# A change to a kernel

A Trainium2 kernel in Tile. Each change is traced through the code before it is run; then its result is given, and at the end why.

## The inputs

From the reference program:

~~~python
D_MODEL = 1024
BATCH = 1
SEQ = 1024
DEPTH = 2
MEM_LEN = 256
BRANCH_WIDTH = D_MODEL // 2
N_BRANCH = 3
DA_QK_DIM = 64
DA_V_DIM = 2 * DA_QK_DIM
DA_WIDTH = BRANCH_WIDTH
DA_HEADS = DA_WIDTH // DA_V_DIM
DA_QK_WIDTH = 2 * DA_HEADS * DA_QK_DIM
RW_HEAD = 64
RW_WIDTH = BRANCH_WIDTH
RW_HEADS = RW_WIDTH // RW_HEAD
RW_DECAY_LORA = 64
RW_AAA_LORA = 64
RW_SHIFT_WIDTH = 3 * RW_WIDTH + RW_DECAY_LORA + RW_AAA_LORA
MU_SPLITS = (RW_WIDTH, 2 * RW_WIDTH, 3 * RW_WIDTH, 3 * RW_WIDTH + RW_DECAY_LORA)
CA_HEADS = 4
CA_WIDTH = BRANCH_WIDTH
CA_HEAD_DIM = CA_WIDTH // CA_HEADS
ROPE_THETA = 500000.0
ROPE_FRAC = 4
Q_BLOCK = 128
NORM_EPS = 1e-6
GN_EPS = 64e-5
IN_SIZES = (
    DA_QK_WIDTH, DA_QK_WIDTH, DA_WIDTH, DA_WIDTH,
    RW_WIDTH, RW_WIDTH, RW_WIDTH, RW_DECAY_LORA, RW_AAA_LORA,
    RW_WIDTH,
    CA_WIDTH, CA_WIDTH,
    N_BRANCH * D_MODEL,
)
IN_WIDTH = sum(IN_SIZES)
IN_SPLITS = tuple(sum(IN_SIZES[:i + 1]) for i in range(len(IN_SIZES) - 1))
def setup_inputs(seed: int = 0) -> dict:
    key = jax.random.key(seed)
    ks = jax.random.split(key, 24)
    L = DEPTH
    n = lambda k, shape, s: s * jax.random.normal(k, shape, jnp.float32)
    return {
        'x': n(ks[0], (BATCH, SEQ, D_MODEL), 1.0),
        'mem': n(ks[1], (BATCH, MEM_LEN, D_MODEL), 1.0),
        'norm_g': 1.0 + n(ks[2], (L, D_MODEL), 0.05),
        'mem_norm_g': 1.0 + n(ks[3], (L, D_MODEL), 0.05),
        'w_in': n(ks[4], (L, D_MODEL, IN_WIDTH), D_MODEL ** -0.5),
        'w_mem_kv': n(ks[5], (L, D_MODEL, 2 * CA_WIDTH), D_MODEL ** -0.5),
        'da_q_norm': 1.0 + n(ks[6], (L, DA_QK_DIM), 0.05),
        'da_k_norm': 1.0 + n(ks[7], (L, DA_QK_DIM), 0.05),
        'da_lambda': n(ks[8], (L, 4, DA_QK_DIM), 0.1),
        'da_subln': 1.0 + n(ks[9], (L, DA_V_DIM), 0.05),
        'rw_mu': jax.random.uniform(ks[10], (L, RW_SHIFT_WIDTH), jnp.float32),
        'rw_w0': -3.0 + n(ks[11], (L, RW_WIDTH), 1.0),
        'rw_w_up': n(ks[12], (L, RW_DECAY_LORA, RW_WIDTH), 0.1),
        'rw_a0': n(ks[13], (L, RW_WIDTH), 0.1),
        'rw_a_up': n(ks[14], (L, RW_AAA_LORA, RW_WIDTH), RW_AAA_LORA ** -0.5),
        'rw_k_k': 0.85 + n(ks[15], (L, RW_WIDTH), 0.05),
        'rw_k_a': 1.0 + n(ks[16], (L, RW_WIDTH), 0.05),
        'rw_r_k': n(ks[17], (L, RW_HEADS, RW_HEAD), 0.1),
        'rw_ln_g': 1.0 + n(ks[18], (L, RW_WIDTH), 0.05),
        'rw_ln_b': n(ks[19], (L, RW_WIDTH), 0.02),
        'ca_q_norm': 1.0 + n(ks[20], (L, CA_HEAD_DIM), 0.05),
        'ca_k_norm': 1.0 + n(ks[21], (L, CA_HEAD_DIM), 0.05),
        'w_branch': n(ks[22], (L, N_BRANCH, BRANCH_WIDTH, D_MODEL), BRANCH_WIDTH ** -0.5),
        'w_out': n(ks[23], (L, D_MODEL, D_MODEL), D_MODEL ** -0.5),
    }
def setup_inputs(seed=0):
    import zlib
    import numpy as np
    out = dict(_drawn_inputs(seed))
    spreads = {}
    factors = {'mem_norm_g': 8.0,
     'da_q_norm': 3.146,
     'da_k_norm': 3.028,
     'da_lambda': 3.619,
     'da_subln': 3.262,
     'rw_a0': 3.156,
     'rw_k_k': 3.698,
     'rw_ln_b': 6.058,
     'ca_q_norm': 8.0,
     'ca_k_norm': 8.0}
    for name, (base, spread) in spreads.items():
        noise = np.random.default_rng([zlib.crc32(name.encode()), seed]).standard_normal(out[name].shape)
        drawn = base * np.exp(spread * noise) if base else spread * noise
        out[name] = __import__('jax').numpy.asarray(drawn.astype(out[name].dtype))
    for name, factor in factors.items():
        out[name] = (out[name] * factor).astype(out[name].dtype)
    return out
~~~

## The kernel

This version passes the check below. Parts that the changes do not touch are left out, as marked.

~~~python
import math
from contextlib import ExitStack
from itertools import islice
import numpy as np
import concourse.bass as bass
import concourse.tile as tile
from concourse import mybir
from concourse._compat import with_exitstack
F32 = mybir.dt.float32
F32R = mybir.dt.float32r
BF16 = mybir.dt.bfloat16
I32 = mybir.dt.int32
AF = mybir.ActivationFunctionType
ALU = mybir.AluOpType
AX = mybir.AxisListType
P = 128
S = 1024
D = 1024
DEPTH = 2
NK = D // P
M = 256
NT = S // P
C = 64
EPS = 1e-6
# ... lines 25 to 27 left out
T_DAQ, T_DAK, T_DAV, T_DAZ = 0, 4, 8, 12
# ... lines 29 to 31 left out
_sizes = dict(g=8, mg=8, mu=13, w0=4, a0=4, kk=4, ka=4, rk=4, lg=4, lb=4,
              caq=1, cak=1, daq=1, dak=1, sub=1)
PC, _o = {}, 0
for _k, _n in _sizes.items():
    PC[_k] = (_o, _o + _n)
    _o += _n
NPAR = _o
_csizes = dict(ident=128, bones=128, mask=128)
CC, _o = {}, 0
for _k, _n in _csizes.items():
    CC[_k] = (_o, _o + _n)
    _o += _n
NCON = _o
# ... lines 45 to 51 stand in the diff
def constants():
    c = np.zeros((P, NCON), np.float32)
    def part(name):
        return c[:, CC[name][0]:CC[name][1]]
    part("ident")[:] = np.eye(P)
    blk = np.arange(P) // 64
    part("bones")[:] = blk[:, None] == blk[None, :]
    att = np.zeros((P, 2 * S + P), np.float32)
    s = np.arange(64)[:, None]
    t = np.arange(64)[None, :]
    m = np.concatenate([s <= t, s < t], axis=1)
    part("mask")[:] = np.concatenate([m, m], axis=0)
    att[:, 2 * S:] = np.where(np.arange(P)[:, None] >= np.arange(P)[None, :], 0.0, NEG)
    inv = (np.float32(1.0) / (np.float32(500000.0) ** (np.arange(0, 16, 2, dtype=np.float32) / np.float32(16)))).astype(np.float32)
    ang = (np.arange(S, dtype=np.float32)[None, :] * inv[:, None]).astype(np.float32).astype(np.float64)
    att[:, :S] = 1.0
    for b in (0, 8, 64, 72):
        att[b:b + 8, :S] = np.cos(ang)
        att[b:b + 8, S:2 * S] = np.sin(ang) if b % 64 else -np.sin(ang)
    return c, att
def layout(inp):
# ... lines 73 to 79 left out
    def twice(a):
        return np.concatenate([a, a], axis=1)[:, :, None]
    lam = np.broadcast_to(f["da_lambda"].reshape(L, 1, 256), (L, P, 256))
    par = np.concatenate([
# ... lines 84 to 86 left out
        twice(f["da_q_norm"]), twice(f["da_k_norm"]), f["da_subln"][:, :, None]], axis=2)
# ... lines 88 to 103 left out
def trunk(ctx, tc, io, out, layers=DEPTH, dump=None):
    nc = tc.nc
    PSUM, DRAM = bass.MemoryType.PSUM, bass.MemoryType.DRAM
    cp = ctx.enter_context(tc.tile_pool(name="cp", bufs=1))
    lp = ctx.enter_context(tc.tile_pool(name="lp", bufs=1))
    hp = ctx.enter_context(tc.tile_pool(name="hp", bufs=1))
    wp = ctx.enter_context(tc.tile_pool(name="wp", bufs=2))
    tp = ctx.enter_context(tc.tile_pool(name="tp", bufs=2))
    dp = ctx.enter_context(tc.tile_pool(name="dp", bufs=1, space=DRAM))
    pj = ctx.enter_context(tc.tile_pool(name="pj", bufs=2, space=PSUM))
    pa = ctx.enter_context(tc.tile_pool(name="pa", bufs=2, space=PSUM))
    pu = ctx.enter_context(tc.tile_pool(name="pu", bufs=1, space=PSUM))
    pg = ctx.enter_context(tc.tile_pool(name="pg", bufs=3, space=PSUM))
# ... lines 117 to 135 left out
    def ttv(o, a, b, op, eng=None):
        (eng or nc.vector).tensor_tensor(o, a, b, op=op)
    def stt(o, a, s, b, op0, op1):
        nc.vector.scalar_tensor_tensor(o, a, s, b, op0=op0, op1=op1)
# ... lines 140 to 142 left out
    def rsqrt(o, ms, n, scale, eps, post=1.0, tag="rs"):
        v = tp.tile([P, 16], F32, name="rs_v", tag=tag + "_v")[:, :n]
        t = tp.tile([P, 16], F32, name="rs_t", tag=tag + "_t")[:, :n]
        i = tp.tile([P, 16], I32, name="rs_i", tag=tag + "_i")[:, :n]
        nc.vector.tensor_scalar(v, ms, scale, eps, op0=ALU.mult, op1=ALU.add)
        nc.vector.tensor_scalar(i, v.bitcast(I32), 1, None, op0=ALU.arith_shift_right)
        nc.vector.tensor_scalar(i, i, -1, 0x5F3759DF, op0=ALU.mult, op1=ALU.add)
        y = i.bitcast(F32)
        for k in range(3):
            ttv(t, y, y, ALU.mult)
            stt(t, t, -0.5, v, ALU.mult, ALU.mult)
            if k < 2:
                stt(y, t, 1.5, y, ALU.add, ALU.mult)
            else:
                stt(o, t, 1.5, y, ALU.add, ALU.mult)
        if post != 1.0:
            nc.vector.tensor_scalar(o, o, post, None, op0=ALU.mult)
    def weight(src, eng=None, wp=wp):
        raw = wp.tile([P, 8 * P], F32, name="w_raw", tag="w_raw", bufs=2)
# ... lines 162 to 174 left out
    def half(h):
        return slice(h * 512, h * 512 + 512)
    def project(h, l, j, take, eng=None):
        w = weight(io["w_in"][l, j], eng)
        for hf in range(2):
            ps = pj.tile([P, 512], F32, name="ps_pj", tag="pj")
            product(ps, w, h, NK, slice(0, P), half(hf))
            taken(take, hf, ps)
    later = []
    def taken(take, hf, ps):
        old = later[:]
# ... lines 186 to 189 left out
        for n, then in old:
# ... lines 191 to 195 left out
    def put_off(then, n=1):
        later.append((n, then))
    def in_steps(gen, n=2):
        def then():
            if next(gen, then) is not then:
                put_off(then, n)
        put_off(then)
    def run_later():
        while later:
            later.pop(0)[1]()
    def transpose(o, i):
        nc.tensor.transpose(o, i, ident)
    def token_sums(ps, sq, n, rhs, first=True, last=True):
# ... lines 209 to 212 left out
    def token_sums3(mp, ss, sq, rhs, bufs=2, eng=None):
# ... lines 214 to 217 left out
        def sums(first, ss=ss):
# ... lines 219 to 233 left out
    def pcol(l, name, i=0):
        return par[:, l, PC[name][0] + i:PC[name][0] + i + 1]
    y_d = dp.tile([3, 4, P, S], F32, name="y_d")
    z_d = dp.tile([3, 4, P, S], F32, name="z_d")
# ... lines 238 to 261 left out
        m = lp.tile([P, 13 + 8 + 8 + 4 + 8 + 8], F32, name="misc", tag="misc")
# ... lines 263 to 281 left out
        nc.vector.tensor_scalar(q["sub"], pc("sub"), 1.0 - lam_init, None, op0=ALU.mult)
# ... lines 283 to 288 left out
        nc.vector.tensor_reduce(e2, pr, axis=AX.X, op=ALU.add)
# ... lines 290 to 299 left out
    def memory_norm(kb, mp, mt):
# ... lines 301 to 307 left out
        ss = pg.tile([P, 512], F32, name="ps_ss", tag="g")
# ... lines 309 to 322 left out
    def memory_store(mp, l, kv, r2, gqk):
        for jj in range(2):
            sq = mp.tile([P, 512], F32, name="sq", bufs=2)
            nc.scalar.activation(sq, kv[:, jj * 2:jj * 2 + 2, :].rearrange("p j m -> p (j m)"), AF.Square)
            if jj == 0:
                first = sq
        yield
        ss = pg.tile([P, 512], F32, name="ps_ss", tag="g")
# ... lines 331 to 334 left out
        ttv(rv, ss[:, :8].rearrange("p (j t) -> p j t", t=2), r2[:, 2:4].unsqueeze(1).to_broadcast([P, 4, 2]), ALU.mult)
        rsqrt(r, r, 8, 1.0 / P, EPS)
        ttv(rv, rv, r2[:, 0:2].unsqueeze(1).to_broadcast([P, 4, 2]), ALU.mult)
        yield
        for jj in range(2):
            rb = pg.tile([P, 512], F32, name="ps_rb", tag="g")
            spread(rb, r[:, jj * 4:jj * 4 + 4], 4, 1)
            js = slice(jj * 2, jj * 2 + 2)
            stt(kv[:, js, :].rearrange("p j m -> p (j m)"), kv[:, js, :].rearrange("p j m -> p (j m)"),
                gqk[:, l:l + 1], rb, ALU.mult, ALU.mult)
            yield
        for j in range(4, 8, 2):
            pt = pg.tile([P, 512], F32, name="ps_t", tag="g")
            for t in range(4):
                transpose(pt[:, t * P:(t + 1) * P], kv[:, j + t // 2, (t % 2) * P:(t % 2) * P + P])
            kvt = kv[:, j:j + 2, :].rearrange("p j (t d) -> p j t d", t=2)
            for t in range(2):
                nc.scalar.activation(kvt[:, :, t, :], pt.rearrange("p (j t d) -> p j t d", j=2, t=2)[:, :, t, :], AF.Copy,
                                     scale=r2[:, t:t + 1])
        for j in (0, 4):
            nc.gpsimd.dma_start(kv_d[l, j:j + 4].rearrange("j p m -> p j m"), kv[:, j:j + 4, :])
    def take_silu(n, i):
        def take(hf, ps):
            th = tp.tile([P, 512], F32, name="z_t", tag="tb", bufs=TB)
            nc.scalar.activation(th, ps, AF.Tanh, scale=0.5)
            stt(th, th, 1.0, ps, ALU.add, ALU.mult)
            nc.gpsimd.dma_start(z_d[n, i][:, half(hf)], th)
        return take
    def take_gate(n, d):
        def take(hf, ps):
            tg = tp.tile([P, 512], F32, name="z_t", tag="tb", bufs=TB)
            nc.scalar.activation(tg, ps, AF.Tanh, scale=0.5)
            nc.gpsimd.dma_start(g_d[n, d][:, half(hf)], tg)
        return take
# ... lines 369 to 374 stand in the diff
        def steps(self, h, l):
            ahead = None
            for t, (j, take) in enumerate(self.items):
                w = ahead or weight(io["w_in"][l, j])
                ahead = weight(io["w_in"][l, self.items[t + 1][0]]) if t + 1 < len(self.items) else None
                for hf in range(2):
                    ps = pj.tile([P, 512], F32, name="ps_pj", tag="pj")
                    n = 0
                    for k in range(NK):
                        for a, b in ((0, 0), (0, 1), (1, 0)):
                            nc.tensor.matmul(ps, w[a][:, k, :], h[b][:, k, half(hf)],
                                             start=n == 0, stop=n == 3 * NK - 1)
                            n += 1
# ... lines 388 to 394 stand in the diff
                    next(self.gen)
        def until(self, n):
            while self.done < n:
                next(self.gen)
    def shifted(l, q, mp, mi, hf, ps, carry, o):
        m = mp.tile([P, 513], F32, name="sh_m", bufs=2)
        if hf == 0:
            nc.gpsimd.memset(m[:, 0:1], 0.0)
        else:
            nc.scalar.copy(m[:, 0:1], carry)
        nc.scalar.activation(m[:, 1:513], ps, AF.Identity, scale=pcol(l, "mu", mi))
        if hf == 0:
            nc.scalar.copy(carry, m[:, 512:513])
        stt(o, ps, q["omu"][:, mi:mi + 1], m[:, 0:512], ALU.mult, ALU.add)
    def lora_inputs(l, q, h, ch, mp):
        lw = [ch.tile([P, S], F32R, name=f"lw{i}") for i in range(2)]
        carry = mp.tile([P, 1], F32, name="carry", bufs=4)
        def take(hf, ps):
# ... lines 413 to 415 left out
            for i in range(2):
                a, b = (slice(0, 64), slice(64, 128))[::1 - 2 * i]
                nc.scalar.activation(lw[i][a, half(hf)], raw[a], AF.Copy)
                ttv(lw[i][b, half(hf)], raw[a], lw[i][a, half(hf)].bitcast(F32), ALU.subtract)
        project(h, l, T_LORA, take)
        return lw
    def lora_weights(l, mp):
# ... lines 423 to 426 left out
        for i in range(2):
            a, b = (slice(0, 64), slice(64, 128))[::1 - 2 * i]
            nc.scalar.activation(hi[i][a], raw[a], AF.Copy)
            nc.scalar.activation(hi[i][b], raw[a], AF.Copy)
# ... lines 431 to 433 left out
    def rwkv_project(l, q, h, mp, lora, lw, dc, p):
# ... lines 435 to 437 left out
        def tile(hf, n, shape=(P, 512), bufs=2):
            T[hf][n] = mp.tile(list(shape), F32, name="o_" + n, bufs=bufs)
            return T[hf][n]
# ... lines 441 to 469 left out
        def take_k(hf, ps):
# ... lines 471 to 477 left out
            def then():
                sums(hf == 0)
                rn = mp.tile([P, 8], F32, name="rn", bufs=2)
                nc.vector.tensor_scalar(rn, ss[:, hf * 8:hf * 8 + 8], 2.0, 2e-24, op0=ALU.mult, op1=ALU.max)
                nc.vector.reciprocal(rn, rn)
                b = tp.tile([P, 512], F32, name="spread", tag="ta", bufs=TA)
                nc.scalar.copy(b.rearrange("p (j f) -> p j f", f=C), rn.unsqueeze(2).to_broadcast([P, 8, C]))
                def then2():
                    rb = pg.tile([P, 512], F32, name="ps_rb", tag="g")
                    for j in range(4):
                        transpose(rb[:, j * P:(j + 1) * P], b[:, j * P:(j + 1) * P])
                    di, dd = t["dn"][:, :, 1:65], t["dd"]
                    ra, kb = tile(hf, "ra", (P, 8, P)), tile(hf, "kb", (P, 8, P), 1)
                    stt(ra[:, :, 64:128], c3(k), q["nkk"][:, p:p + 1], dd[:, :, 0:64], ALU.mult, ALU.mult)
                    stt(k, k, pcol(l, "kk", p), rb, ALU.mult, ALU.mult)
                    stt(k, t["ta"], 1.0, k, ALU.add, ALU.mult)
                    ttv(kb[:, :, 0:64], c3(t["kf"]), di, ALU.mult, nc.gpsimd)
                    ttv(kb[:, :, 64:128], c3(k), di, ALU.mult)
                    store(kb_d, kb.rearrange("p c t -> p (c t)"), hf)
                put_off(then2)
# ... lines 498 to 502 left out
        def take_r(hf, ps):
# ... lines 504 to 509 left out
            def then():
                pb = pg.tile([P, 512], F32, name="ps_bo", tag="g")
                nc.tensor.matmul(pb, bones, r, start=True, stop=True)
                ttv(t["v"], pb, t["v"], ALU.mult)
                store(bv_d, t["v"], hf)
            put_off(then)
        carry = {n: mp.tile([P, 1], F32, name="carry_" + n, bufs=2) for n in "kvr"}
        for hf in range(2):
            decay(hf)
        ss = pu.tile([P, 512], F32, name="ps_ss", tag="u")
        for t, take in ((T_RWK, take_k), (T_RWV, take_v), (T_RWR, take_r)):
            project(h, l, t + p, take)
    def rwkv_run(l, ch, dc, sts, fill):
# ... lines 523 to 531 left out
        def scores(x):
            x["sc"] = ch.tile([P, 4, 4, 2, P], F32, name="sc")
            for pr, hd, hc, _ in heads:
                ps = pg.tile([P, 512], F32, name="ps_sc", tag="g")
                for c in range(4):
                    nc.tensor.matmul(ps[:, c * P:(c + 1) * P], x["kb"][hc, pr, c, :], x["ra"][hc, pr, c, :],
                                     start=True, stop=True)
                ttv(x["sc"][:, pr, :, hd, :], ps.rearrange("p (n t) -> p n t", t=P),
                    mask.unsqueeze(1).to_broadcast([P, 4, P]), ALU.mult)
# ... lines 541 to 611 left out
        def chunk(x, a, c, n, yn):
# ... lines 613 to 622 left out
            if n < 15:
                d = pu.tile([P, 512], F32, name="ps_e", tag="u")
                for pr, hd, hc, cols in heads:
                    nc.tensor.matmul(d[hc, pr * 64:pr * 64 + 64], kn[:, pr, c, hc], vu[:, pr, c, hc], start=pr == 0, stop=True,
                                     skip_group_check=True)
# ... lines 628 to 638 left out
            for pr, hd, hc, cols in heads:
                nc.tensor.matmul(a[0:64, cols], sc[:, pr, c, hd, 0:64], vu[:, pr, c, hc], start=False, stop=True,
                                 skip_group_check=True)
# ... lines 642 to 654 left out
        def finish(yn, qt):
            for du in range(2):
                both = slice(du * 2, du * 2 + 2)
                zs = ch.tile([P, 2, 256], F32, name="rzs", bufs=2)
                bv = ch.tile([P, 2, 256], F32, name="rbv", bufs=2)
                nc.sync.dma_start(zs, z_d[1, both][:, :, qt * 256:qt * 256 + 256].rearrange("e p t -> p e t"))
                nc.sync.dma_start(bv, bv_d[qt][:, both])
                ps = pg.tile([P, 512], F32, name="ps_y", tag="g")
                for j in range(4):
                    p = du * 2 + j // 2
                    transpose(ps[:, j * P:(j + 1) * P], yn[:, j % 2, p * P:p * P + P])
                y = ch.tile([P, 2, 256], F32, name="ry", bufs=2)
                for e in range(2):
                    nc.scalar.activation(y[:, e, :], ps[:, e * 256:e * 256 + 256], AF.Identity,
                                         scale=pcol(l, "lg", du * 2 + e), bias=pcol(l, "lb", du * 2 + e))
                ttv(y, y, bv, ALU.add)
                ttv(y, y, zs, ALU.mult, nc.gpsimd)
                nc.gpsimd.dma_start(y_d[1, both][:, :, qt * 256:qt * 256 + 256].rearrange("e p t -> p e t"), y)
        x = load(0)
        fill(F_0)
        old = None
        for qt in range(4):
            scores(x)
            by_tokens(x)
            ahead = load(qt + 1) if qt < 3 else None
# ... lines 680 to 695 left out
            old = (yn, qt)
# ... lines 697 to 700 left out
    def cross_queries(mp):
        x = dict(q=mp.tile([P, S], F32, name="cq", bufs=3), es=mp.tile([P, NT], F32, name="ces", bufs=3))
        def take(hf, ps):
# ... lines 704 to 707 left out
            def then():
                if hf == 0:
                    x["ss"] = pu.tile([P, 512], F32, name="ps_ss", tag="u")
                sums(hf == 0, x["ss"][:, hf * 4:])
                if hf == 1:
                    rsqrt(x["es"], x["ss"][:, :NT], NT, 1.0 / P, EPS, post=P ** -0.5)
            put_off(then)
        return x, take
    def cross_run(mp, kT, vm, i, x, fill):
        zs = mp.tile([P, S], F32, name="zs", bufs=1)
        nc.sync.dma_start(zs, z_d[2, i])
        pT = [mp.tile([P, S], F32, name="dwT", bufs=2) for _ in range(2)]
        def scores(t2):
            ps = pg.tile([P, 512], F32, name="ps_c", tag="g")
            for u in range(2):
                t = t2 * 2 + u
                nc.tensor.matmul(ps[:, u * M:u * M + M], x["q"][:, t * P:t * P + P], kT[:, i, :], start=True, stop=True)
            mx = mp.tile([P, 2], F32, name="cmx", bufs=2)
            ls = mp.tile([P, 2], F32, name="cls", bufs=2)
            pv = ps.rearrange("p (u m) -> p u m", u=2)
            nc.vector.tensor_reduce(mx, pv, axis=AX.X, op=ALU.max)
            stt(mx, mx, -1.0, x["es"][:, t2 * 2:t2 * 2 + 2], ALU.mult, ALU.mult)
            e = mp.tile([P, 2, M], F32, name="ce", bufs=3)
            for u in range(2):
                t = t2 * 2 + u
                nc.scalar.activation(e[:, u, :], pv[:, u, :], AF.Exp, scale=x["es"][:, t:t + 1], bias=mx[:, u:u + 1],
                                     accum_out=ls[:, u:u + 1])
            nc.vector.reciprocal(ls, ls)
            for u in range(2):
                nc.vector.tensor_scalar(e[:, u, :], e[:, u, :], ls[:, u:u + 1], None, op0=ALU.mult)
            return e
        def turn(t2, e):
            pt = pa.tile([P, 512], F32, name="ps_t", tag="a")
            for u in range(2):
                for m in range(2):
                    transpose(pt[:, (m * 2 + u) * P:(m * 2 + u + 1) * P], e[:, u, m * P:m * P + P])
            for m in range(2):
                nc.vector.tensor_copy(pT[m][:, t2 * 256:t2 * 256 + 256], pt[:, m * 256:m * 256 + 256])
        ee = []
        for t2 in range(4):
            ee.append(scores(t2))
            fill(C_S)
            if t2:
                turn(t2 - 1, ee[t2 - 1])
                fill(C_T)
        fill(C_E)
        turn(3, ee[3])
        fill(C_E)
        for hf in range(2):
            ps = pg.tile([P, 512], F32, name="ps_o", tag="g")
            for m in range(2):
                nc.tensor.matmul(ps, vm[:, i, m, :], pT[m][:, half(hf)], start=m == 0, stop=m == 1)
# ... lines 760 to 784 stand in the diff
                rsqrt(r, ss[0][:, :16], 16, 1.0 / 64, EPS)
                bs = [spread_by_tokens(r[:, hf * 8:hf * 8 + 8], 4, 2) for hf in range(2)]
                def then():
                    for hf in range(2):
                        rb = pa.tile([P, 512], F32, name="ps_rb", tag="a")
                        for j in range(4):
# ... lines 791 to 800 stand in the diff
                    if hf == 0:
                        ss.append(pu.tile([P, 512], F32, name="ps_ss", tag="u"))
# ... lines 803 to 914 stand in the diff
            if (n, d) in early:
                tg = []
                for hf in range(2):
                    tg.append(tp.tile([P, 512], F32, name="tg", tag="tb" if hf else "ta", bufs=TB if hf else TA))
                    nc.sync.dma_start(tg[hf], g_d[n, d][:, half(hf)])
                return lambda: tg
            return lambda: project_gate(n, d)
        def project_gate(n, d):
            wg = weight(io["w_in"][l, T_GATE + n * 8 + d])
            tg = []
            for hf in range(2):
                ps = pj.tile([P, 512], F32, name="ps_pj", tag="pj")
                product(ps, wg, h, NK, slice(0, P), half(hf))
                tg.append(tp.tile([P, 512], F32, name="tg", tag="tb" if hf else "ta", bufs=TB if hf else TA))
                nc.scalar.activation(tg[hf], ps, AF.Tanh, scale=0.5)
            return tg
        def branch(si):
            if si < len(steps):
                return weight(io["w_branch"][l, steps[si][1], steps[si][2] // 2], wp=mp)
        ahead = [gate(*steps[0])]
        wnext = branch(0)
        for si, (ni, n, d) in enumerate(steps):
            if d == 0:
# ... lines 938 to 944 stand in the diff
                wb, wnext = wnext, branch(si + 2)
            if si + 1 < len(steps):
                ahead.append(gate(*steps[si + 1]))
            for hf, tg in enumerate(ahead.pop(0)()):
                pb = pg.tile([P, 512], F32, name="ps_b", tag="g")
                k3 = 0
                for i in range(4):
                    for a, b in ((0, yh), (0, yl), (1, yh)):
                        nc.tensor.matmul(pb, wb[a][:, i, (d % 2) * P:(d % 2) * P + P], b[i][:, half(hf)],
                                         start=k3 == 0, stop=k3 == 11)
                        k3 += 1
                if ni == 0:
                    stt(mg[:, d, half(hf)], tg, 1.0, pb, ALU.add, ALU.mult)
                else:
                    stt(tg, tg, 1.0, pb, ALU.add, ALU.mult)
                    ttv(mg[:, d, half(hf)], mg[:, d, half(hf)], tg, ALU.add)
    def project_out(l, mp, mg, hnext):
        last = l == layers - 1
        hh, hl = hnext
        for hf in range(2):
            for k in range(NK):
                split(hh[:, k, half(hf)], hl[:, k, half(hf)], mg[:, k, half(hf)], nc.vector)
        for hf in range(2):
            x1 = mp.tile([P, NK, 512], F32, name="x1", bufs=2)
            ss = pg.tile([P, 512], F32, name="ps_ss", tag="g")
            for d in range(NK):
                w = weight(io["w_out"][l, d], nc.vector)
                xo = mp.tile([P, 512], F32, name="xo", bufs=3)
                nc.sync.dma_start(xo, (io["xT"] if l == 0 else x_d)[d][:, half(hf)])
                n = 2 if last and hf == 1 and d == NK - 1 else 1
                for i in range(n):
                    toks = slice(i * 512 // n, (i + 1) * 512 // n)
                    at = slice(hf * 512 + toks.start, hf * 512 + toks.stop)
                    ps = pj.tile([P, 512], F32, name="ps_pj", tag="pj")[:, toks]
                    product(ps, w, hnext, NK, slice(0, P), at)
                    stt(x1[:, d, toks], ps, 0.25, xo[:, toks], ALU.mult, ALU.add)
# ... lines 981 to 996 left out
    class Halves:
        def __init__(self):
            self.t = {}
        def add(self, hf):
            self.t[hf] = hp.tile([P, NK, 512], F32R, name=f"hl{hf}", tag=f"hl{hf}")
# ... lines 1002 to 1007 left out
        for hf in range(2):
# ... lines 1009 to 1011 left out
        for hf in range(2):
# ... lines 1013 to 1016 left out
    def begin(kb):
        xs = [hp.tile([P, NK, 512], F32, name="x_0", tag="hl1")]
# ... lines 1019 to 1021 left out
        with tc.tile_pool(name="mem", bufs=1) as mm, tc.tile_pool(name="x0", bufs=2) as mp:
            with tc.high_priority(), tc.manual_schedule(
                    engines={mybir.EngineType.PE, mybir.EngineType.DVE, mybir.EngineType.Activation}):
                xs.append(mp.tile([P, NK, 512], F32, name="x_1", bufs=1))
                tiles = [(l, j) for l in range(layers) for j in range(8)]
                raws, ws, pss = {}, {}, {}
                def load(s):
                    raws[s] = wp.tile([P, 8 * P], F32, name="w_raw", tag="w_raw", bufs=2) if s % 3 < 2 else                         mp.tile([P, 8 * P], F32, name="m_raw", bufs=1)
# ... lines 1030 to 1044 left out
                def tile_product(s):
                    l, j = tiles[s]
                    w = [t.rearrange("p (k c) -> p k c", k=NK) for t in ws[s]]
                    pss[s] = (pg.tile([P, 512], F32, name="ps_m", tag="g") if s % 2 else
# ... lines 1049 to 1138 left out
                todo[14].append(lambda: rwz.append(weight(io["w_in"][0, T_RWZ], nc.vector)))
# ... lines 1140 to 1144 left out
                rwz.append(weight(io["w_in"][0, T_RWZ + 1], nc.vector))
# ... lines 1146 to 1150 left out
    kb = tc.tile_pool(name="kvb", bufs=1, side="right")
    kvb = kb.__enter__()
    h, store = begin(kvb)
    for l in range(layers):
# ... lines 1155 to 1157 left out
        def gate():
            g = queue.pop(0)
            early.add(g)
            return T_GATE + g[0] * 8 + g[1], take_gate(*g)
        dense = Dense(h, l)
        units = {}
        def lazy(*name):
            return lambda hf, ps: units[name](hf, ps)
        silus = [(T_CAZ + i, take_silu(2, i)) for i in range(4)] + [(T_DAZ + i, take_silu(0, i)) for i in range(4)]
        for i in range(EARLY):
            dense.add(*gate())
            if i % 3 == 0 and i:
                for _ in range(min(2, len(silus))):
                    dense.add(*silus.pop(0))
        assert not silus
        n_ca = []
        for i in range(4):
# ... lines 1175 to 1180 stand in the diff
                nc.gpsimd.memset(st, 0.0)
            dc = sp.tile([P, 4, 16], F32, name="dc")
            with tc.tile_pool(name="rwj", bufs=2) as mp:
                if l:
                    first_silus(h, [weight(io["w_in"][l, T_RWZ + p]) for p in range(2)])
                else:
                    in_steps(step for i in range(layers) for step in store(i))
                lora = lora_weights(l, mp)
                lw = lora_inputs(l, q, h, mp, mp)
                project(h, l, T_RWZ + 2, take_silu(1, 2))
                for p in range(4):
                    rwkv_project(l, q, h, mp, lora, lw, dc, p)
                project(h, l, T_RWZ + 3, take_silu(1, 3))
                run_later()
                if l == 0:
                    kb.__exit__(None, None, None)
            with tc.tile_pool(name="ch", bufs=1) as ch, tc.manual_schedule(engines={mybir.EngineType.PE}):
                dense.limit = n_ca[0] - 1
                rwkv_run(l, ch, dc, sts, dense.fill)
                dense.until(n_ca[0] - 1)
        with tc.tile_pool(name="kvp", bufs=1) as kp, tc.tile_pool(name="cap", bufs=2) as mp, \
                tc.manual_schedule(engines={mybir.EngineType.PE}):
# ... lines 1203 to 1207 left out
            for i in range(2):
                x, units["c", i] = cross_queries(mp)
                us.append(x)
                dense.until(n_ca[i])
            for i in range(4):
                if i < 2:
                    x, units["c", i + 2] = cross_queries(mp)
                    us.append(x)
                dense.limit = n_ca[i + 2]
# ... lines 1217 to 1223 stand in the diff
            nc.sync.dma_start(neg, io["att"][:, 2 * S:])
            identb = mp.tile([P, P], BF16, name="identb", bufs=1)
# ... lines 1226 to 1253 stand in the diff
                merge(l, h, mp, mg, early)
            if dump is not None and l == layers - 1:
                dump(nc, y_d=y_d, z_d=z_d, mg=mg)
            hn = new_h()
            with tc.tile_pool(name="oup", bufs=1) as mp:
                project_out(l, mp, mg, hn)
            h = hn
def kernel(**inputs):
    import concourse.bacc as _bacc
    from concourse.bass_utils import run_bass_kernel_spmd as _run
    nc = _bacc.Bacc("TRN2", target_bir_lowering=False, num_devices=1)
    arrays, io = {}, {}
    for name, a in layout(inputs).items():
        arrays[f"in_{name}_dram"] = a
        io[name] = nc.dram_tensor(f"in_{name}_dram", a.shape, F32, kind="ExternalInput").ap()
    out = nc.dram_tensor("out_0_dram", (NK, P, S), F32, kind="ExternalOutput").ap()
# ... lines 1270 to 1272 left out
    return np.ascontiguousarray(r.results[0]["out_0_dram"].reshape(D, S).T)[None]
~~~

## The check

Each version is built for the chip and then run in the instruction-level simulator with its race detector on. The run must end, and the outputs must be finite and agree with the reference within bounds. A version can fail by a data race, a semaphore race, a deadlock, NaN or inf, wrong values, a read of memory that it has not written, or a refusal by the build. The simulator fills memory that was never written with NaN and refuses most reads of bytes that still belong to an earlier tile. Tile gives a tile its slot at its first write; tiles of one tag take their slots in the order in which the code first writes them, while other ready work may be reordered; a deadlock over slots is found when the kernel is built.

## Change 1, to the kernel above

~~~diff
--- before.py
+++ after.py
@@ -45,7 +45,8 @@
 F_0, F_INV, F_H, F_U, F_S, F_END = 40, 147, (18, 8), 7, 6, 60
 EARLY = 15
 C_S, C_T, C_E = 7, 3, 6
-FD = (0, 1, 1, 1)
+D_A, D_B, D_C, D_T = (4, 5, 5, 6, 6, 6, 7, 7), (0, 0, 0, 0, 6, 6, 6, 6), (12, 12, 12, 11, 5, 5, 5, 5), (14, 14)
+L_SUM, L_RB, L_ROPE, L_V = 16, 20, 24, 8
 STEPS = [(n, d) for n in (1, 2, 0) for d in range(NK)]
 TA, TB = 2, 2
 ORDER = [s for s in STEPS[::2] + STEPS[1::2] if s[1]]
@@ -369,6 +370,7 @@
     class Dense:
         def __init__(self, h, l):
             self.items, self.done, self.limit, self.gen = [], 0, 0, self.steps(h, l)
+            self.n, self.due = 0, []
         def add(self, j, take):
             self.items.append((j, take))
             return len(self.items)
@@ -388,7 +390,16 @@
                             if n == 3 * NK:
                                 taken(take, hf, ps)
                                 self.done = t + hf
+                            self.n += 1
+                            while self.due and self.due[0][0] <= self.n:
+                                self.due.pop(0)[1]()
                             yield
+        def after(self, n, then):
+            self.due.append((self.n + n, then))
+            self.due.sort(key=lambda d: d[0])
+        def flush(self):
+            while self.due:
+                self.due.pop(0)[1]()
         def fill(self, n):
             for _ in range(n):
                 if self.done < self.limit:
@@ -760,25 +771,35 @@
             y = mp.tile([P, 512], F32, name="cy", bufs=2)
             ttv(y, ps, zs[:, half(hf)], ALU.mult)
             nc.gpsimd.dma_start(y_d[2, i][:, half(hf)], y)
-    def diff_prepare(l, q, mp, rope):
+    def diff_prepare(l, q, mp, rope, after):
         cos, sin, rot = rope
-        x = dict(es=mp.tile([P, NT, 2], F32, name="des", bufs=2), k=mp.tile([P, S], F32, name="dk", bufs=1),
-                 q=mp.tile([P, S], F32, name="dq", bufs=1), v=mp.tile([P, NT, P], F32, name="dv", bufs=2))
+        x = {}
+        shapes = dict(es=([P, NT, 2], 2), k=([P, S], 1), q=([P, S], 1), v=([P, NT, P], 3))
+        def tile(n):
+            if n not in x:
+                x[n] = mp.tile(shapes[n][0], F32, name="d" + n, bufs=shapes[n][1])
+            return x[n]
         def rotate(n):
             g = x[n]
             for c in (0, 64):
-                nc.sync.dma_start(rot[n][c:c + 8, :], g[c + 8:c + 16, :])
-                nc.sync.dma_start(rot[n][c + 8:c + 16, :], g[c:c + 8, :])
+                nc.sync.dma_start(rot[c:c + 8, :], g[c + 8:c + 16, :])
+                nc.sync.dma_start(rot[c + 8:c + 16, :], g[c:c + 8, :])
+            sns = []
             for hf in range(2):
-                sn = mp.tile([P, 512], F32, name="dsn", bufs=2)
-                ttv(sn, rot[n][:, half(hf)], sin[:, half(hf)], ALU.mult, nc.gpsimd)
-                ttv(g[:, half(hf)], g[:, half(hf)], cos[:, half(hf)], ALU.mult)
-                ttv(g[:, half(hf)], g[:, half(hf)], sn, ALU.add)
+                sns.append(mp.tile([P, 512], F32, name="dsn", bufs=2))
+                ttv(sns[hf], rot[:, half(hf)], sin[:, half(hf)], ALU.mult, nc.gpsimd)
+            def then():
+                for hf in range(2):
+                    ttv(g[:, half(hf)], g[:, half(hf)], cos[:, half(hf)], ALU.mult)
+                for hf in range(2):
+                    ttv(g[:, half(hf)], g[:, half(hf)], sns[hf], ALU.add)
+            after(L_ROPE, then)
         def taker(n):
-            g, ss = x[n], []
+            ss = []
             def rest():
+                g = x[n]
                 if n == "q":
-                    rsqrt(x["es"].rearrange("p t c -> p (t c)"), ss[0][:, :16], 16, 1.0 / 64, EPS, post=0.125)
+                    rsqrt(tile("es").rearrange("p t c -> p (t c)"), ss[0][:, :16], 16, 1.0 / 64, EPS, post=0.125)
                     rotate(n)
                     return
                 r = mp.tile([P, 16], F32, name="dkr", bufs=2)
@@ -791,10 +812,10 @@
                             transpose(rb[:, j * P:(j + 1) * P], bs[hf][:, j * P:(j + 1) * P])
                         ttv(g[:, half(hf)], g[:, half(hf)], rb, ALU.mult)
                     rotate(n)
-                put_off(then)
+                after(L_RB, then)
             def take(hf, ps):
                 sq = mp.tile([P, 512], F32, name="sq", bufs=2)
-                nc.scalar.activation(g[:, half(hf)], ps, AF.Identity, scale=pcol(l, "da" + n))
+                nc.scalar.activation(tile(n)[:, half(hf)], ps, AF.Identity, scale=pcol(l, "da" + n))
                 nc.scalar.activation(sq, ps, AF.Square)
                 sums = token_sums3(mp, None, sq, hindb)
                 def then():
@@ -803,112 +824,143 @@
                     sums(hf == 0, ss[0][:, hf * 8:])
                     if hf == 1:
                         rest()
-                put_off(then)
+                after(L_SUM, then)
             return take
         def take_v(hf, ps):
-            vt = mp.tile([P, 512], F32, name="dsn", bufs=2)
+            vt = mp.tile([P, 512], F32, name="dvt", bufs=1)
             nc.scalar.copy(vt, ps)
             def then():
                 pt = pa.tile([P, 512], F32, name="ps_t", tag="a")
                 for j in range(4):
                     transpose(pt[:, j * P:j * P + P], vt[:, j * P:j * P + P])
-                nc.scalar.copy(x["v"][:, hf * 4:hf * 4 + 4, :].rearrange("p t d -> p (t d)"), pt)
-            put_off(then)
+                nc.scalar.copy(tile("v")[:, hf * 4:hf * 4 + 4, :].rearrange("p t d -> p (t d)"), pt)
+            after(L_V, then)
         return x, dict(k=taker("k"), q=taker("q"), v=take_v)
-    def diff_run(l, q, te, mp, identb, negb, kl, i, x, beside):
-        qk, v, es = x, x["v"], x["es"]
-        zs = te.tile([P, S], F32, name="zs", bufs=1)
-        nc.sync.dma_start(zs, z_d[0, i])
+    def diff_split(mp, kl, x):
         qs = [mp.tile([P, S], F32R, name="dqs", bufs=2) for _ in range(2)]
         kh = [mp.tile([P, S], F32R, name="dkh", bufs=2) for _ in range(2)]
+        x["s"] = qs, kh
         rows = (slice(0, 64), slice(64, 128))
         for hf in range(2):
             hs = half(hf)
             for c in range(2):
+                a = rows[c]
+                nc.scalar.activation(qs[c][a, hs], x["q"][a, hs], AF.Copy)
+                nc.scalar.activation(kh[c][a, hs], x["k"][a, hs], AF.Copy)
+            for c in range(2):
                 a, b = rows[c], rows[1 - c]
-                nc.scalar.activation(qs[c][a, hs], qk["q"][a, hs], AF.Copy)
-                ttv(qs[c][b, hs], qk["q"][a, hs], qs[c][a, hs].bitcast(F32), ALU.subtract)
-                nc.scalar.activation(kh[c][a, hs], qk["k"][a, hs], AF.Copy)
-                nc.scalar.activation(kh[c][b, hs], qk["k"][a, hs], AF.Copy)
-                ttv(kl[c][a, hs], qk["k"][a, hs], kh[c][a, hs].bitcast(F32), ALU.subtract)
-        ov = te.tile([P, NT, P], F32, name="dov", bufs=1)
-        oss = te.tile([P, NT], F32, name="doss", bufs=2)
-        def scores(t):
+                ttv(qs[c][b, hs], x["q"][a, hs], qs[c][a, hs].bitcast(F32), ALU.subtract)
+                ttv(kl[c][a, hs], x["k"][a, hs], kh[c][a, hs].bitcast(F32), ALU.subtract)
+                nc.scalar.activation(kh[c][b, hs], x["k"][a, hs], AF.Copy)
+            yield
+    def diff_run(l, q, te, mp, identb, negb, kl, i, x, fill, tail, ahead):
+        (qs, kh), v, es = x["s"], x["v"], x["es"]
+        own = {}
+        def scores(t, c, ps1, upto):
             nk = (t + 1) * P
-            nb = 1 if nk <= 512 else 2
-            ee, ll = [], []
-            for c in range(2):
-                mx = mp.tile([P, 2], F32, name="dmx", bufs=4)
-                ls = mp.tile([P, 2], F32, name="dls", bufs=4)
-                pss = []
-                for b in range(nb):
-                    n = min(512, nk - b * 512)
-                    ps = pg.tile([P, 512], F32, name="ps_d", tag="g")
-                    last = b == nb - 1
-                    tok, key = slice(t * P, t * P + P), slice(b * 512, b * 512 + n)
-                    nc.tensor.matmul(ps[:, :n], qs[c][:, tok], kh[c][:, key], start=True, stop=False,
-                                     skip_group_check=True)
-                    nc.tensor.matmul(ps[:, :n], qs[c][:, tok], kl[c][:, key], start=False, stop=not last,
-                                     skip_group_check=True)
-                    if last:
-                        nc.tensor.matmul(ps[:, n - P:n], identb, negb, start=False, stop=True, skip_group_check=True)
-                    nc.vector.tensor_reduce(mx[:, b:b + 1], ps[:, :n], axis=AX.X, op=ALU.max)
-                    pss.append((ps, n))
-                if nb == 2:
-                    ttv(mx[:, 0:1], mx[:, 0:1], mx[:, 1:2], ALU.max)
-                stt(mx[:, 0:1], mx[:, 0:1], -1.0, es[:, t, c:c + 1], ALU.mult, ALU.mult)
-                e = mp.tile([P, S], F32, name="de", bufs=4)
-                for b, (ps, n) in enumerate(pss):
-                    nc.scalar.activation(e[:, b * 512:b * 512 + n], ps[:, :n], AF.Exp, scale=es[:, t, c:c + 1],
-                                         bias=mx[:, 0:1], accum_out=ls[:, b:b + 1])
-                if nb == 2:
+            for b in range(len(ps1), upto):
+                n = min(512, nk - b * 512)
+                ps = pg.tile([P, 512], F32, name="ps_d", tag="g")
+                last = (b + 1) * 512 >= nk
+                tok, key = slice(t * P, t * P + P), slice(b * 512, b * 512 + n)
+                nc.tensor.matmul(ps[:, :n], qs[c][:, tok], kh[c][:, key], start=True, stop=False, skip_group_check=True)
+                nc.tensor.matmul(ps[:, :n], qs[c][:, tok], kl[c][:, key], start=False, stop=not last,
+                                 skip_group_check=True)
+                if last:
+                    nc.tensor.matmul(ps[:, n - P:n], identb, negb, start=False, stop=True, skip_group_check=True)
+                if b == 0:
+                    own["mx", c] = mp.tile([P, 2], F32, name="dmx", bufs=4)
+                nc.vector.tensor_reduce(own["mx", c][:, b:b + 1], ps[:, :n], axis=AX.X, op=ALU.max)
+                ps1.append((ps, n))
+        def exps(t, c, pss):
+            mx, ls = own["mx", c], mp.tile([P, 2], F32, name="dls", bufs=4)
+            if len(pss) == 2:
+                ttv(mx[:, 0:1], mx[:, 0:1], mx[:, 1:2], ALU.max)
+            stt(mx[:, 0:1], mx[:, 0:1], -1.0, es[:, t, c:c + 1], ALU.mult, ALU.mult)
+            e = mp.tile([P, S], F32, name="de", bufs=4)
+            for b, (ps, n) in enumerate(pss):
+                nc.scalar.activation(e[:, b * 512:b * 512 + n], ps[:, :n], AF.Exp, scale=es[:, t, c:c + 1],
+                                     bias=mx[:, 0:1], accum_out=ls[:, b:b + 1])
+            return e, ls
+        def combine(t, ee, ll):
+            nk = (t + 1) * P
+            for ls in ll:
+                if nk > 512:
                     ttv(ls[:, 0:1], ls[:, 0:1], ls[:, 1:2], ALU.add)
-                ee.append(e)
-                ll.append(ls)
-            return ee, ll
-        def finish(t, ee, ll):
-            nk = (t + 1) * P
-            nb = 1 if nk <= 512 else 2
             cf = mp.tile([P, 2], F32, name="dcf", bufs=2)
             nc.vector.reciprocal(cf[:, 0:1], ll[0][:, 0:1])
             nc.vector.reciprocal(cf[:, 1:2], ll[1][:, 0:1])
             stt(cf[:, 1:2], cf[:, 1:2], ll[0][:, 0:1], q["nlam"], ALU.mult, ALU.mult)
             stt(ee[0][:, :nk], ee[1][:, :nk], cf[:, 1:2], ee[0][:, :nk], ALU.mult, ALU.add)
+            return t, ee[0], cf
+        def turn(t, e, cf):
             wT = mp.tile([P, NT, P], F32, name="dwT", bufs=2)
-            for b in range(nb):
+            for b in range(t // 4 + 1):
                 n = min(4, t + 1 - b * 4)
                 pt = pa.tile([P, 512], F32, name="ps_t", tag="a")
                 for j in range(n):
-                    transpose(pt[:, j * P:j * P + P], ee[0][:, (b * 4 + j) * P:(b * 4 + j + 1) * P])
+                    transpose(pt[:, j * P:j * P + P], e[:, (b * 4 + j) * P:(b * 4 + j + 1) * P])
                 dst = wT[:, b * 4:b * 4 + n, :].rearrange("p t k -> p (t k)")
-                if t % 2 == 0:
+                if b == 0:
                     nc.scalar.copy(dst, pt[:, :n * P])
                 else:
                     nc.vector.tensor_copy(dst, pt[:, :n * P])
+            return t, wT, cf
+        def values(t, wT, cf):
+            if t == 0:
+                own["ov"] = te.tile([P, NT, P], F32, name="dov", bufs=1)
+                own["oss"] = te.tile([P, NT], F32, name="doss", bufs=2)
+            ov, oss = own["ov"], own["oss"]
             po = pa.tile([P, 512], F32, name="ps_o", tag="a")
             for j in range(t + 1):
                 nc.tensor.matmul(po[:, :P], wT[:, j, :], v[:, j, :], start=j == 0, stop=j == t)
             nc.scalar.activation(ov[:, t, :], po[:, :P], AF.Identity, scale=cf[:, 0:1])
             jk = mp.tile([P, P], F32, name="djk", bufs=2)
             nc.scalar.activation(jk, ov[:, t, :], AF.Square, accum_out=oss[:, t:t + 1])
-        pend = []
+        old = None
         for t in range(NT):
-            pend.append((t, *scores(t)))
-            if t:
-                finish(*pend.pop(0))
-            if t == 2:
-                run_later()
-        finish(*pend.pop(0))
-        beside()
+            nb = t // 4 + 1
+            com = combine(*old) if old else None
+            p0, p1 = [], []
+            scores(t, 0, p0, nb)
+            e0, l0 = exps(t, 0, p0)
+            fill(D_A[t])
+            scores(t, 1, p1, 1)
+            if nb == 1:
+                e1, l1 = exps(t, 1, p1)
+            tur = turn(*com) if com else None
+            fill(D_B[t])
+            if nb == 2:
+                scores(t, 1, p1, 2)
+                e1, l1 = exps(t, 1, p1)
+            fill(D_C[t])
+            if t == 0 and tail:
+                tail()
+            if tur:
+                values(*tur)
+            old = t, (e0, e1), (l0, l1)
+        com = combine(*old)
+        splits = ahead()
+        next(splits, None)
+        fill(D_T[0])
+        tur = turn(*com)
+        fill(D_T[1])
+        values(*tur)
+        ov, oss = own["ov"], own["oss"]
         rsqrt(oss, oss, NT, 1.0 / P, EPS, tag="ds")
         ttv(ov, ov, oss.unsqueeze(2).to_broadcast([P, NT, P]), ALU.mult)
-        for hf in range(2):
-            pt = pa.tile([P, 512], F32, name="ps_t", tag="a")
-            for j in range(4):
-                transpose(pt[:, j * P:j * P + P], ov[:, hf * 4 + j, :])
-            y = te.tile([P, 512], F32, name="dy", bufs=2)
-            stt(y, pt, q["sub"], zs[:, half(hf)], ALU.mult, ALU.mult)
-            nc.gpsimd.dma_start(y_d[0, i][:, half(hf)], y)
+        next(splits, None)
+        def turning():
+            zs = te.tile([P, S], F32, name="zs", bufs=1)
+            nc.sync.dma_start(zs, z_d[0, i])
+            for hf in range(2):
+                pt = pa.tile([P, 512], F32, name="ps_t", tag="a")
+                for j in range(4):
+                    transpose(pt[:, j * P:j * P + P], ov[:, hf * 4 + j, :])
+                y = te.tile([P, 512], F32, name="dy", bufs=1)
+                stt(y, pt, q["sub"], zs[:, half(hf)], ALU.mult, ALU.mult)
+                nc.gpsimd.dma_start(y_d[0, i][:, half(hf)], y)
+        return turning
     def merge(l, h, mp, mg, early):
         steps = [(ni, n, d) for ni, n in enumerate((1, 2, 0)) for d in range(NK)]
         def gate(ni, n, d):
@@ -938,7 +990,7 @@
                 yh = [mp.tile([P, S], F32R, name="yh", bufs=4) for _ in range(4)]
                 yl = [mp.tile([P, S], F32R, name="yl", bufs=4) for _ in range(4)]
                 for i in range(4):
-                    yr = mp.tile([P, S], F32, name="yr", bufs=2)
+                    yr = mp.tile([P, S], F32, name="yr", bufs=4)
                     nc.sync.dma_start(yr, y_d[n, i])
                     split(yh[i], yl[i], yr, nc.vector)
             if d % 2 == 0:
@@ -1175,6 +1227,12 @@
             n_ca.append(dense.add(T_CAQ + i, lazy("c", i)))
         for i in range(2):
             n_ca.append(dense.add(*gate()))
+        n_da = {}
+        for n, i in [("v", 0), ("k", 0), ("q", 0), ("v", 1)] + [(n, i + (n == "v")) for i in range(1, 4) for n in "kqv"]:
+            if i < 4:
+                n_da[n, i] = dense.add({"v": T_DAV, "k": T_DAK, "q": T_DAQ}[n] + i, lazy(n, i))
+        for i in range(4):
+            n_all = dense.add(*gate())
         with tc.tile_pool(name="st", bufs=1) as sp:
             sts = [(sp.tile([P, 4, P], F32, name=f"st{i}"), sp.tile([P, 4, 64], F32, name=f"sk{i}")) for i in range(2)]
             for st, _ in sts:
@@ -1217,7 +1275,8 @@
                 cross_run(mp, kT, vm, i, us[i], dense.fill)
                 dense.until(n_ca[i + 2])
             run_later()
-        with tc.tile_pool(name="dte", bufs=1) as te, tc.tile_pool(name="atp", bufs=2) as mp:
+        with tc.tile_pool(name="dte", bufs=1) as te, tc.tile_pool(name="atp", bufs=2) as mp, tc.manual_schedule(
+                engines={mybir.EngineType.PE, mybir.EngineType.DVE, mybir.EngineType.Activation}):
             att = mp.tile([P, 2 * S], F32, name="att", bufs=1)
             nc.sync.dma_start(att, io["att"][:, :2 * S])
             neg = tp.tile([P, 512], F32, name="neg", tag="ta", bufs=TA)[:, :P]
@@ -1226,28 +1285,39 @@
             negb = mp.tile([P, P], BF16, name="negb", bufs=1)
             nc.scalar.copy(identb, ident)
             nc.scalar.copy(negb, neg)
-            rot = {n: mp.tile([P, S], F32, name="rot_" + n, bufs=1) for n in "kq"}
-            for n in "kq":
-                nc.gpsimd.memset(rot[n], 0.0)
+            rot = mp.tile([P, S], F32, name="rot", bufs=1)
+            nc.gpsimd.memset(rot, 0.0)
             rope = (att[:, :S], att[:, S:], rot)
             kl = [mp.tile([P, S], F32R, name=f"dkl{c}", bufs=1) for c in range(2)]
             for c, b in enumerate((slice(64, 128), slice(0, 64))):
                 nc.gpsimd.memset(kl[c][b, :].bitcast(F32), 0.0)
-            def prepare_head(i):
-                x, takes = diff_prepare(l, q, mp, rope)
-                for n, tl in (("v", T_DAV), ("k", T_DAK), ("q", T_DAQ)):
-                    project(h, l, tl + i, takes[n])
-                return x
-            def gates(n):
-                for _ in range(n):
-                    project(h, l, *gate())
-            unit = prepare_head(0)
-            gates(1)
-            run_later()
+            xs = []
             for i in range(4):
-                ahead = prepare_head(i + 1) if i < 3 else None
-                diff_run(l, q, te, mp, identb, negb, kl, i, unit, lambda: gates(FD[i]))
-                unit = ahead
+                x, takes = diff_prepare(l, q, mp, rope, dense.after)
+                xs.append(x)
+                for n in takes:
+                    units[n, i] = takes[n]
+            def ahead(i):
+                def splits():
+                    if i < 4:
+                        dense.until(n_da["q", i])
+                        dense.flush()
+                        yield from diff_split(mp, kl, xs[i])
+                return splits
+            dense.limit = n_all
+            dense.until(n_da["q", 0])
+            dense.fill(48)
+            first = ahead(0)()
+            next(first)
+            dense.fill(16)
+            next(first)
+            tail = None
+            for i in range(4):
+                fill = dense.fill if i < 3 else lambda n: dense.fill(int(n * 0.6))
+                tail = diff_run(l, q, te, mp, identb, negb, kl, i, xs[i], fill, tail, ahead(i + 1))
+            dense.until(n_all)
+            dense.flush()
+            tail()
         with tc.tile_pool(name="mgp", bufs=1) as mp1:
             mg = mp1.tile([P, NK, S], F32, name="mg")
             with tc.tile_pool(name="mep", bufs=1) as mp:
~~~

### Trace

1. The hunks in order.
 - Constants: `FD` goes; `D_A..D_T`, `L_SUM`, `L_RB`, `L_ROPE`, `L_V` come.
 - `Dense` gains `n`, `due`, `after` and `flush`. Callbacks now fire between matmuls of the dense stream.
 - `diff_prepare`: tiles `des` (2 slots), `dk` (1), `dq` (1) and `dv` (3) are made lazily. There is one `rot`, the second half of the rotation is delayed, and `dvt` has 1 slot.
 - `diff_split` is new: a generator that writes `dqs`, `dkh` and `kl`, with one yield per half.
 - `diff_run` is split into `scores`, `exps`, `combine`, `turn`, `values` with `fill` between, and it returns `turning`.
 - `merge`: `yr` goes from 2 to 4 slots.
 - Twelve v/k/q items and four gates are added to `dense`.
 - The `atp` block now has manual order on PE, DVE and Activation.
 - The driver loop uses `dense.until`, `fill` and `ahead`.

2. Units of the stream. In `steps`, the `yield` stands inside the `for a, b` loop, so one `next` is one matmul. A half takes 3*8 = 24 and an item 48. `taken(take, hf, ps)` runs with matmul 24 of each half. `self.done = t + hf` gives t+1 after the second half, which equals the count that `add` returned. So `until(n)` stops exactly at the end of item n.

3. Callback order. For k half 0 ending at 24, the sum fires about 16 steps later, and for half 1 (48) at about 64. q half 0 ends at 72 and its sum comes at about 88. Does `ps_ss` in `pu` (one slot) see q's first write before k's `rsqrt`? No: k's `rest` runs at about 64, before 88. The `rb` callback comes at about 84 and the second part of the rotation at about 108. Head 0's q rotation starts at about 112, after k's reads of `rot` were issued. This is ordered.

4. `pg` has three slots. At t=4, `scores(t, 0, p0, 2)` takes two and `exps(t, 0, p0)` reads both. Then `scores(t, 1, p1, 1)` takes one and, after `fill`, `scores(t, 1, p1, 2)` one more. At most two unread scores are open at once, which leaves one slot for other users. The body of `token_sums3` is left out. At t=3, nk=512, `last` is true for b=0 and the width is 512; at t=4, b=1, n=128 and the mask goes to columns 0..127. The indices hold.

5. `pa` has two slots. `turn` writes and copies each `pt` at once, `values` closes its `po` before any fill, and the callbacks write and read together. No callback fires inside those blocks, since they contain no `fill`.

6. Now the one-slot tags. `k=([P, S], 1)` means that head i+1's `dk` takes its slot at its first write, `nc.scalar.activation(tile(n)[:, half(hf)], ps, ...)`. That needs every reader of head i's `dk` to be done. The last readers are in `diff_split`: the Activation copies and the `ttv` into `kl`, half 1 being after the first `yield`. Question: can the stream reach the next head's k, half 0, between the two halves of a split?

7. Item order after q0. The list gives v0 k0 q0 v1, then k1 q1 v2, k2 q2 v3, k3 q3 (`v`,4 is dropped). Count positions from the end of q0:
 - v1 is 1..48, k1 49..96, q1 97..144, v2 145..192, k2 193..240.
 - k1's half 0 take runs at 72, k2's at 216.

 Starting position: the cross block ends with `dense.limit = n_ca[i + 2]` and `until(n_ca[i + 2])`, i=3, so the stream stands before v0. `dense.until(n_da["q", 0])` then reaches position 0.

8. Startup. `dense.fill(48)` gives 48. `next(first)` finds the `until` met, flushes, and issues split half 0 of head 0. `dense.fill(16)` gives 64, and `next(first)` issues half 1. Head 1's `dk` is first written at 72, after both. The startup is clean.

9. Head 0 in `diff_run`, with `fill = dense.fill`.
 - `D_A`: 4+5+5+6+6+6+7+7 = 46.
 - `D_B`: 24.
 - `D_C`: 12+12+12+11+20 = 67.
 - Sum 137. By t: t=0 adds 16 (80), t=1 17 (97), t=2 17 (114), t=3 17 (131), t=4 17 (148), t=5 17 (165), t=6 18 (183), t=7 18 (201).

 The position is 201 when `splits = ahead()` is reached. The limit is `n_all`, far above, so no step is skipped.

10. The end of head 0.
 - `next(splits, None)`: `until(n_da["q", 1])` needs 144 and is already met. `flush` fires pending callbacks. Half 0 of head 1 is read from `x["q"]` and `x["k"]`, then the generator yields.
 - `fill(D_T[0])`: 14 steps, 202..215. The last stops one short of 216.
 - `turn(*com)`.
 - `fill(D_T[1])`: 14 steps, 216..229. Step 216 is matmul 24 of k2's first half, so `taken` runs and the take issues `activation(tile("k")[:, 0:512], ps, ...)` for head 2. This is the first write of a new `dk`.
 - `values(*tur)`, `rsqrt`, `ttv`.
 - Only then the second `next(splits, None)`, which issues `nc.scalar.activation(kh[c][a, hs], x["k"][a, hs], AF.Copy)` for half 1 of head 1, reading the old `dk`.

11. Does anything rescue this order? The middle of `taken` is left out, so the call of `take` is not printed. Its `ps` is in `pj` with two slots, and `later` holds only `put_off` work, so an immediate take is the natural reading. A deferral of whole takes would have to move this one beyond step 229, thirteen matmuls later. Could Activation pass over the waiting write? The block is under `tc.manual_schedule(engines={PE, DVE, Activation})`, so the new write stands ahead of the half 1 copies in Activation's kept order. The write waits for the old tile's release, and the release depends on copies queued behind that write. The Trainium skill's page on the PSUM buffer calls the ScalarE queue strict FIFO, so the engine cannot overtake either. This is a closed cycle over a single slot.

12. `dq` for comparison: q2 half 0 ends at 264, after the split, so only `dk` is caught. `dv` with 3 slots: v3 is first written after 288, when v0 is finished. `dqs` and `dkh` take two slots per head, and head 1's writes follow head 0's last `scores` in order. These hold.

13. `kl` half 0 is overwritten for head 1 after the scores of t=7 were issued, so Tile's dependencies order it. The zeroed rows of `kl[c]` (64..127 for c=0) are disjoint from `kl[c][a, hs]`. `dvt` with one slot: the next half's copy comes 24 steps on, its reader fires at 8. The new memory is `dv` +4 KiB and `dvt` +2 KiB, against one `rot` less (4 KiB) and `dy` 2 KiB less, so growth there is nil. `yr` adds 8 KiB in `mep`, whose total cannot be formed.

14. Weighing. The one fault found is the `dk` slot: head 2's first write at dense step 216 sits in Activation's order before the half 1 reads of head 1's tile. It does not depend on data or timing. No race arises from it, since the allocator refuses to share the slot. A slot cycle of this kind is expected to be reported while the kernel is built, before any value is computed. The forecast is a deadlock; the residual doubt is the hidden part of `taken`.

Verdict before the run: it deadlocks (chance of passing: 10 in 100).

### Result

The version deadlocked.

~~~text
DeadlockException: Deadlock detected!
Tile misc_12478 (needed by I-12479, InstTensorScalarPtr from kernel.py::272) is waiting for a slot of tag 'misc' (without tag= or offset=, a tile's tag is its name) of pool 'lp' (bufs=1); all of that tag's slots are held by misc_1033.
Tile zs_9339 (needed by I-9340, InstDMACopy from kernel.py::955) is waiting for a slot of tag 'zs' (without tag= or offset=, a tile's tag is its name) of pool 'dte' (bufs=1); all of that tag's slots are held by zs_8492.
Tile w_raw_8987 (needed by I-8990, InstDMACopy from kernel.py::165) is waiting for a slot of tag 'w_raw' (without tag= or offset=, a tile's tag is its name) of pool 'wp' (bufs=2); all of that tag's slots are held by w_raw_8480, w_raw_8735.
Tile dk_8372 (needed by I-8373, InstActivation from kernel.py::818) is waiting for a slot of tag 'dk' (without tag= or offset=, a tile's tag is its name) of pool 'atp' (bufs=1); all of that tag's slots are held by dk_7662.
If the tiles on a line above must be live at the same time, raise bufs= for their tag or give some of them another tag.
  line 1340, in kernel: with tile.TileContext(nc) as tc:
~~~

## Trying a fix

Step 10 found it: `dk_8372`, waiting on `dk_7662`, is head 2's first write at 216. Head 3's, at 360, likewise precedes head 2's split at 366. The repair must delay both writes without growing SBUF: one gate moved between v2 and k2 adds 48 steps.

~~~diff
--- before.py
+++ after.py
@@ -1232,5 +1232,7 @@
             if i < 4:
                 n_da[n, i] = dense.add({"v": T_DAV, "k": T_DAK, "q": T_DAQ}[n] + i, lazy(n, i))
-        for i in range(4):
+            if (n, i) == ("v", 2):
+                dense.add(*gate())
+        for i in range(3):
             n_all = dense.add(*gate())
         with tc.tile_pool(name="st", bufs=1) as sp:
~~~

Head 2's `dk` write moves to 264, after head 1's last split at 229; head 3's moves to 408, after 394. The `dq` writes fall at 312 and 456. q2 ends at 336 and q3 at 480, before their splits at 366 and 531. Gate count, total steps and memory stay. The remaining risk is a space shortage or another slot cycle in left-out lines, so a pass is likely but not certain. Chance of passing: 80 in 100.

The patched version passed the check.

The run confirms that moving one gate suffices in the simulator; the patched version was not run on a chip. The patch cures the order and gives up one later gate as filler. Of the two `dk` writes that it moves, head 3's has the smaller margin, 14 steps (394 to 408); head 1's write, which it does not move, keeps a margin of 8 (64 to 72). "The repair must delay both writes" is too strong: issuing the splits earlier, by smaller fills, also breaks the cycle.

## Why change 1 failed

In a kept engine order, a tile's first write must not stand before a read of the tile whose slot it needs, nor before anything that such a read waits for. Here Activation's copies of head 1's half 1 stood behind the write to head 2's `dk`. The rule comes from the one slot of `k=([P, S], 1)`, the order that `tc.manual_schedule` keeps, and the message.

Before the change, `prepare_head(i + 1)` also preceded `diff_run` of head i over one slot. That block had no manual order, so ready copies could pass the waiting write.

On a chip. The build stops while the instructions are being ordered, so no program exists and nothing reaches a chip.

The trace in hindsight. Steps 9 and 10 decided it, with 201, 215 and the write at 216. Step 11 closed the cycle with Activation's kept order.

The recount agrees on 46, 24, 67, 137, 216 and 229. The trace stopped at head 2's write and did not carry the count on to head 3's at 360, which would have closed a second cycle.

Step 11 rested on a guess, that the left-out middle of `taken` calls the take at once. The result, with `dk_8372` needed by an `InstActivation`, supports it. Step 7 took the starting position from a block that is partly left out. Step 4 left the body of `token_sums3` open, and step 13 formed no total for `mep`. The patched version keeps those lines and passes, so neither stops it in the simulator.

To carry over. When work is interleaved by step counts and the engine order is kept, add up the counts to the first write of each one-slot tile. Compare that with the step at which the old tile's last reader is issued, for every head.
